# A change to a kernel

A Trainium2 kernel in raw Bass. Each change is traced through the code before it is run; then its result is given, and at the end why.

## The inputs

From the reference program:

~~~python
D_MODEL = 1024
BATCH = 1
SEQ = 2048
DEPTH = 2
EPS = 1e-6
GLA_HEADS = 4
GLA_DK = 64
GLA_DV = 128
GLA_GATE_RANK = 16
GLA_TAU = 16.0
GLA_CHUNK = 64
GLA_WIDTH = GLA_HEADS * GLA_DV
MLA_HEADS = 4
MLA_Q_RANK = 256
MLA_KV_RANK = 128
MLA_NOPE = 128
MLA_ROPE = 64
MLA_V = 128
MLA_QBLOCK = 128
MLA_WIDTH = MLA_HEADS * MLA_V
ROPE_THETA = 10000.0
SG_GROUPS = 8
SG_WIDTH = 2 * D_MODEL
SG_CHUNK = 128
N_EVEN = (DEPTH + 1) // 2
N_ODD = DEPTH // 2
EVEN_SPLITS = (GLA_HEADS * GLA_DK, GLA_HEADS * GLA_DK, GLA_WIDTH, GLA_GATE_RANK, GLA_GATE_RANK, GLA_WIDTH,
               MLA_Q_RANK, MLA_KV_RANK, MLA_ROPE, MLA_WIDTH)
EVEN_IN = sum(EVEN_SPLITS)
ODD_IN = 3 * SG_WIDTH
kernel_name = "hybrid_gla_mla_gmlp_encoder"
_drawn_inputs = setup_inputs
def setup_inputs(seed: int = 0) -> dict:
    key = jax.random.key(seed)
    ks = jax.random.split(key, 32)
    nrm = lambda k, shape, s: jax.random.normal(k, shape, jnp.float32) * s
    gain = lambda k, shape: 1.0 + nrm(k, shape, 0.02)
    D = D_MODEL
    x = nrm(ks[0], (BATCH, SEQ, D), 1.0)
    c = nrm(ks[1], (BATCH, D), 1.0)
    positions = jnp.arange(SEQ, dtype=jnp.int32)[None, :] + jax.random.randint(ks[2], (BATCH, 1), 0, 1024, jnp.int32)
    return {
        "x": x,
        "c": c,
        "positions": positions,
        "w_mod": nrm(ks[3], (DEPTH, D, 3 * D), 0.5 * D ** -0.5),
        "b_mod": nrm(ks[4], (DEPTH, 3 * D), 0.1),
        "g_pre": gain(ks[5], (DEPTH, D)),
        "g_post": gain(ks[6], (DEPTH, D)),
        "w_in_e": nrm(ks[7], (N_EVEN, D, EVEN_IN), D ** -0.5),
        "gla_w_gate_f": nrm(ks[8], (N_EVEN, GLA_GATE_RANK, GLA_HEADS * GLA_DK), GLA_GATE_RANK ** -0.5),
        "gla_b_gate_f": nrm(ks[9], (N_EVEN, GLA_HEADS * GLA_DK), 0.5),
        "gla_w_gate_b": nrm(ks[10], (N_EVEN, GLA_GATE_RANK, GLA_HEADS * GLA_DK), GLA_GATE_RANK ** -0.5),
        "gla_b_gate_b": nrm(ks[11], (N_EVEN, GLA_HEADS * GLA_DK), 0.5),
        "gla_g_norm": gain(ks[12], (N_EVEN, GLA_DV)),
        "mla_g_q": gain(ks[13], (N_EVEN, MLA_Q_RANK)),
        "mla_w_uq": nrm(ks[14], (N_EVEN, MLA_Q_RANK, MLA_HEADS * (MLA_NOPE + MLA_ROPE)), MLA_Q_RANK ** -0.5),
        "mla_g_kv": gain(ks[15], (N_EVEN, MLA_KV_RANK)),
        "mla_w_ukv": nrm(ks[16], (N_EVEN, MLA_KV_RANK, MLA_HEADS * (MLA_NOPE + MLA_V)), MLA_KV_RANK ** -0.5),
        "w_out_e": nrm(ks[17], (N_EVEN, GLA_WIDTH + MLA_WIDTH, D), (GLA_WIDTH + MLA_WIDTH) ** -0.5),
        "w_in_o": nrm(ks[18], (N_ODD, D, ODD_IN), D ** -0.5),
        "sg_g_norm": gain(ks[19], (N_ODD, SG_WIDTH)),
        "sg_b_norm": nrm(ks[20], (N_ODD, SG_WIDTH), 0.02),
        "sg_w_s": nrm(ks[21], (N_ODD, SG_GROUPS, SG_CHUNK, SG_CHUNK), SG_CHUNK ** -0.5),
        "sg_b_s": 1.0 + nrm(ks[22], (N_ODD, SG_GROUPS, SG_CHUNK), 0.1),
        "w_out_o": nrm(ks[23], (N_ODD, SG_WIDTH, D), SG_WIDTH ** -0.5),
    }
def setup_inputs(seed=0):
    import zlib
    import numpy as np
    out = dict(_drawn_inputs(seed))
    spreads = {}
    factors = {'g_pre': 3.381,
     'g_post': 6.079,
     'gla_g_norm': 8.0,
     'mla_g_q': 8.0,
     'mla_g_kv': 8.0,
     'sg_g_norm': 8.0,
     'sg_b_norm': 8.0,
     'sg_b_s': 2.708}
    for name, (base, spread) in spreads.items():
        noise = np.random.default_rng([zlib.crc32(name.encode()), seed]).standard_normal(out[name].shape)
        drawn = base * np.exp(spread * noise) if base else spread * noise
        out[name] = __import__('jax').numpy.asarray(drawn.astype(out[name].dtype))
    for name, factor in factors.items():
        out[name] = (out[name] * factor).astype(out[name].dtype)
    return out
~~~

## The kernel

This version passes the check below. Parts that the changes do not touch are left out, as marked.

~~~python
from contextlib import ExitStack
import numpy as np
import concourse.bass as bass
from concourse import mybir
F32 = mybir.dt.float32
F32R = mybir.dt.float32r
I32 = mybir.dt.int32
ALU = mybir.AluOpType
ACT = mybir.ActivationFunctionType
AX = mybir.AxisListType.X
ds = bass.ds
P = 128
D = 1024
S = 2048
KD = D // P
NT = S // P
# ... lines 17 to 20 left out
MH, NOPE, ROPE, MV = 4, 128, 64, 128
# ... lines 22 to 39 left out
def emit(nc, a, out):
# ... lines 41 to 46 left out
    x1 = scratch("x1", (S, D))
# ... lines 48 to 51 left out
    with ExitStack() as ctx:
# ... lines 53 to 56 left out
        K = 1024
        base = (nc.sbuf_base + 63) // 64 * 64
        ident = at("ident", base, [P, P])
        ones = at("ones", base + 512, [P, P])
        mod_a = at("mod_a", base + 1024, [P, 2, KD])
        mod_b = at("mod_b", base + 1088, [P, 2, KD])
        cvec = at("cvec", base + 1152, [P, KD])
        gpre = at("gpre", base + 1184, [P, 2, KD])
        small = at("small", base + 1248, [P, 80])
        gate = at("gate", base + 1568, [P, 2, D])
        negh = at("negh", base + 1568 + 8 * K, [P, 16])
        zero = at("zero", base + 1632 + 8 * K, [P, 8])
        eps = small[:, 52:53]
        H0 = base + 1664 + 8 * K
        hTh = at("hTh", H0, [P, KD, S], F32R)
        hTl = at("hTl", H0 + 64 * K, [P, KD, S], F32R)
        X0 = H0 + 128 * K
        macc0 = at("macc0", H0 + 36 * K, [P, 2, 2 * D])
        mw0 = at("mw0", H0 + 4 * K, [P, 4, 2 * D])
        whi0 = at("whi0", X0, [P, 2, KD, P], F32R)
        wlo0 = at("wlo0", X0 + 8 * K, [P, 2, KD, P], F32R)
        wraw0 = at("wraw0", X0 + 16 * K, [P, 2, D])
        xt = at("xt", X0 + 24 * K, [P, 2, 4, D])
        pev = at("pev", X0 + 56 * K, [P, 2, 512])
        nt32 = at("nt32", X0 + 60 * K, [P, 4, 512])
        xt4 = at("xt4", H0 + 112 * K, [P, 4, D])
        xt5 = at("xt5", X0, [P, 4, D])
        nt1 = at("nt1", X0 + 58 * K, [P, 4, 512])
        junk1 = at("junk1", X0 + 66 * K, [P, D])
        wraw1 = at("wraw1", X0 + 58 * K, [P, 2, D])
        whi1 = at("whi1", X0, [P, 2, KD, P], F32R)
        wlo1 = at("wlo1", X0 + 8 * K, [P, 2, KD, P], F32R)
        W0, W1 = (wraw0, whi0, wlo0), (wraw1, whi1, wlo1)
        PS = ctx.enter_context(nc.psum_tensor("PS", [P, 8, 512], F32))
        s_const = sem("s_const")
        s_set = sem("s_set")
        s_csl = sem("s_csl")
        def const_load(sp):
            sp.dma_start(cvec[:, :], a["cvec"]).then_inc(s_const, 16)
            sp.dma_start(ident[:, :], a["cst"][:, C_ID:C_ID + P]).then_inc(s_const, 16)
            sp.dma_start(gpre[:, :, :], a["gpre"]).then_inc(s_const, 16)
        def const_pool(pool):
            pool.memset(ones[:, :], 1.0).then_inc(s_set, 1)
            pool.memset(negh[:, :], -0.5).then_inc(s_set, 1)
            pool.memset(zero[:, :], 0.0).then_inc(s_set, 1)
            pool.memset(eps, EPS).then_inc(s_set, 1)
        def const_act(act):
            act.wait_ge(s_const, 48)
# ... lines 105 to 110 stand in the diff
        s_mod = sem("s_mod")
        def mod_rows(sp):
            sp.wait_ge(s_mz, 1)
            sp.dma_start(macc0[0:1, :, 0:D], a["bmod"][0:1, 0:2 * D].rearrange("o (h d) -> o h d", h=2)).then_inc(s_gp, 16)
# ... lines 115 to 150 stand in the diff
        s_xn = sem("s_xn")
        s_tp = sem("s_tp")
        s_hh = sem("s_hh")
        s_hl = sem("s_hl")
        def x_tile(g, t):
            return xt[:, g % 2, t, :] if g < 4 else (xt4 if g == 4 else xt5)[:, t, :]
        def norm_load(sp, l, groups):
            src = a["x"] if l == 0 else x1
            for g in groups:
                q = g % 4
                if l == 0 and g >= 2:
                    sp.wait_ge(s_tp, 8 * (g - 1))
                if g >= 6:
                    sp.wait_ge(s_tp, 8 * g)
                if l:
                    for u in range(2):
                        sp.wait_ge(s_ost[u], 32 * (q + 1))
                dst = xt[:, g % 2, :, :] if l == 0 else (xt4 if g == 4 else xt5)[:, :, :]
                sp.dma_start(dst, src[q * 512:(q + 1) * 512, :].rearrange("(t p) d -> p t d", p=P)
                             ).then_inc(s_x[g % 2], 16)
        s_h32 = [sem("s_h32a"), sem("s_h32d")]
        junk = hTl[:, 6:8, 3 * 512:4 * 512]
        def norm_act_front(act, g):
            act.wait_ge(s_x[g % 2], 16 * (g // 2 + 1))
            for t in range(4):
                n = 4 * g + t
                if n:
                    act.wait_ge(s_sq, n)
                c = 32 + 4 * (g % 2) + t
                act.activation(junk if g < 4 else junk1[:, :].rearrange("p (a b) -> p a b", a=2),
                               x_tile(g, t).rearrange("p (a b) -> p a b", a=2), ACT.Square,
                               accum_out=small[:, c:c + 1]).then_inc(s_sq, 1)
        def h_block(m):
            return (m % 8, slice((m // 8 % 4) * 512, (m // 8 % 4 + 1) * 512))
        def h_bank(m):
            return (2, 3, 6, 7, 4, 5)[m % 32 % 6]
        def nt(l):
            return nt1 if l else nt32
        def norm_act(act, m):
            l, (k, b) = m // 32, h_block(m)
            if m % 32 == 0:
                act.wait_ge(s_mod, 2 * l + 2)
            if k % 2 == 0:
                act.wait_ge(s_tp, m + 1)
                if m >= 4:
                    act.wait_ge(s_hl, m - 3)
                act.activation(nt(l)[:, m % 4, :], PS[:, h_bank(m), :], ACT.Identity, bias=mod_b[:, l, k:k + 1],
                               scale=mod_a[:, l, k:k + 1]).then_inc(s_h32[0], 1)
                act.activation(hTh[:, k, b], PS[:, h_bank(m), :], ACT.Identity, bias=mod_b[:, l, k:k + 1],
# ... lines 200 to 203 left out
        def norm_pool_front(pool, g):
            for p in range(2):
# ... lines 206 to 208 left out
                pool.tensor_scalar(small[:, r], small[:, c], 1.0 / D, EPS, ALU.mult, ALU.add).then_inc(s_rs, 1)
# ... lines 210 to 217 left out
        def norm_dve(dve, g):
            l = g // 4
            for m in range(8 * g, 8 * g + 8, 2):
                k = (m + 1) % 8
                dve.wait_ge(s_tp, m + 2)
                if m % 32 == 0:
                    dve.wait_ge(s_mod, 2 * l + 2)
                if m >= 4:
                    dve.wait_ge(s_hl, m - 2)
                dve.tensor_scalar(nt(l)[:, (m + 1) % 4, :], PS[:, h_bank(m + 1), :], mod_a[:, l, k:k + 1], mod_b[:, l, k:k + 1],
                                  ALU.mult, ALU.add).then_inc(s_h32[1], 1)
# ... lines 229 to 234 left out
        def norm_pe(pe, m):
            g, k = m // 8, m % 8
            if k == 0:
                pe.wait_ge(s_xn, 4 * (g + 1))
            if m % 32 >= 6:
                pe.wait_ge(s_hl, m - 5)
            elif m == 36:
                pe.wait_ge(s_oz, 2 * NT + 4)
            for t in range(4):
                o, x = PS[:, h_bank(m), t * P:(t + 1) * P], x_tile(g, t)[:, k * P:(k + 1) * P]
                mm = pe.transpose(o, x, ident[:, :])
            mm.then_inc(s_tp, 1)
# ... lines 247 to 254 left out
            sp.dma_start(w[0][:, s, :], a[name][ds(2 * i + s, 1), :, :].rearrange("a p f -> p (a f)")
                         ).then_inc(s_wr[s], 16)
        def tile_split(pool, g, h, s, w):
            hi = w[1][:, s, :, :].rearrange("p k c -> p (k c)")
            lo = w[2][:, s, :, :].rearrange("p k c -> p (k c)")
            pool.wait_ge(s_wr[s], (h + 1) * 16)
            pool.wait_ge(s_pb, 15 if isinstance(g, int) and g == 2 else 4 * g + 4)
            pool.tensor_tensor(hi, w[0][:, s, :], zero[:, 0:1].broadcast_to([P, D]), ALU.add).then_inc(s_whi, 1)
            pool.wait_ge(s_whi, g + 1)
            pool.tensor_tensor(lo, w[0][:, s, :], hi.bitcast(F32), ALU.subtract).then_inc(s_wlo, 1)
        def tile_block(pe, s, tb, bank, w, normed=None):
            b = slice(tb * 512, (tb + 1) * 512)
            for k in range(KD):
                if normed is not None:
                    pe.wait_ge(s_hl, normed + k + 1)
                pe.matmul(PS[:, bank, :], w[1][:, s, k, :], hTh[:, k, b], start=(k == 0), stop=False)
                pe.matmul(PS[:, bank, :], w[1][:, s, k, :], hTl[:, k, b], start=False, stop=False)
                mm = pe.matmul(PS[:, bank, :], w[2][:, s, k, :], hTh[:, k, b], start=False, stop=(k == KD - 1))
            mm.then_inc(s_pb, 1)
        NBLK = 4 * N_TILES
        BLOCKS = [(j % 2, j // 2) for j in range(8)] + [(j // 4, j % 4) for j in range(8, NBLK)]
        def proj_load(sp, g):
            tile_load(sp, "wT", g, g // 2, g % 2, W0)
        def proj_split(pool, g):
            tile_split(pool, g, g // 2, g % 2, W0)
        def stored(sp, j):
            sp.wait_ge(s_pst[j % 2], 16 * (j // 2 + 1))
        def proj_store(sp, j):
            g, tb = BLOCKS[j]
            sp.wait_ge(s_pev, j + 1)
            sp.dma_start(projT[g, :, tb * 512:(tb + 1) * 512], pev[:, j % 2, :]).then_inc(s_pst[j % 2], 16)
        def proj_evict(act, j):
            g, tb = BLOCKS[j]
            act.wait_ge(s_pb, 9 + j)
            if j >= 2:
                act.wait_ge(s_pst[j % 2], 16 * (j // 2))
            act.activation(pev[:, j % 2, :], PS[:, j % 2, :], ACT.Silu if g >= T_GZ else ACT.Copy).then_inc(s_pev, 1)
        def proj_block(pe, j):
            g, tb = BLOCKS[j]
            if tb == 0:
                pe.wait_ge(s_wlo, g + 3)
            if j >= 2:
                pe.wait_ge(s_pev, j - 1)
            tile_block(pe, g % 2, tb, j % 2, W0, 8 * tb if j < 8 else None)
        def first_split_act(act, g):
            act.wait_ge(s_wr[g], 16)
            act.activation(whi0[:, g, :, :].rearrange("p k c -> p (k c)"), wraw0[:, g, :], ACT.Copy).then_inc(s_whi, 1)
        def first_split_dve(dve, g):
# ... lines 303 to 321 stand in the diff
                proj_load(sp, g)
            norm_load(sp, 0, (3,))
            for j in range(8):
# ... lines 325 to 334 stand in the diff
                proj_evict(act, 2 * g - 1)
                for k in range(8):
                    norm_act(act, 8 * g + k)
                if g < 3:
                    norm_act_front(act, g + 1)
            proj_evict(act, 6)
            proj_evict(act, 7)
        def start_dve(dve):
# ... lines 343 to 358 stand in the diff
        def start_pool(pool):
            pool.wait_ge(s_const, 48)
            for g in range(4):
# ... lines 362 to 369 stand in the diff
            for j in range(8):
                proj_block(pe, j)
                if j % 2 and j < 7:
                    for k in range(8):
                        norm_pe(pe, 4 * j + 4 + k)
        gb2 = at("gb2", X0 + 69 * K, [P, 4])
        ggn = at("ggn", X0 + 69 * K + 32, [P, 1])
        gtot = at("gtot", X0 + 69 * K + 64, [P, 4, NT])
        gtots = at("gtots", X0 + 69 * K + 320, [P, 4, NT])
        ga = at("ga", X0 + 24 * K, [2 * RANK, S])
        gt1 = at("gt1", X0 + 32 * K, [P, 2, 512])
        greset = at("greset", X0 + 36 * K, [P, 512])
        gw2 = at("gw2", X0 + 38 * K, [2 * RANK, 4 * P])
        gt2 = at("gt2", X0 + 60 * K, [P, 2, 512])
        gcum = at("gcum", X0 + 64 * K, [P, 2, 512])
        s_gc = sem("s_gc")
        s_gm = sem("s_gm")
        s_gl = sem("s_gl")
        s_ga = sem("s_ga")
        s_gmin = sem("s_gmin")
        s_gcum = sem("s_gcum")
        s_gtot = sem("s_gtot")
        s_gst = sem("s_gst")
        NG = 8
        UNITS = [(n, 2 * half + u) for n in (2, 3, 0, 1) for half in range(2) for u in range(2)]
        def gates_load(sp):
            sp.wait_ge(s_tp, 32)
            sp.wait_ge(s_hl, 32)
            for dst, src in ((gw2[:, :], a["w2"]), (gb2[:, :], a["b2"]), (ggn[:, :], a["gnorm"]),
                             (gmask[:, :], a["cst"][:, C_MASK:C_INVF])):
                sp.dma_start(dst, src).then_inc(s_gc, 16)
            stored(sp, 6)
            sp.dma_start(ga[:, :], projT[T_GA, 0:2 * RANK, :]).then_inc(s_gc, 16)
        def gates_store(sp, i):
            for u in range(2):
                n, tb = UNITS[2 * i + u]
                sp.wait_ge(s_gtot, 2 * i + u + 1)
                sp.dma_start(cumT[n, :, tb * 512:(tb + 1) * 512], gcum[:, u, :]).then_inc(s_gst, 16)
        def gates_pe(pe, i):
            if i == 0:
                pe.wait_ge(s_gc, 80)
            if i >= 2:
                pe.wait_ge(s_ga, 6 * (i - 2) + 2)
                pe.wait_ge(s_gmin, 4 * (i - 2) + 2)
            for u in range(2):
                n, tb = UNITS[2 * i + u]
                pe.matmul(PS[:, 2 + 2 * (i % 2) + u, :], gw2[:, n * P:(n + 1) * P], ga[:, tb * 512:(tb + 1) * 512],
                          start=True, stop=True).then_inc(s_gl, 1)
# ... lines 418 to 436 left out
        def gates_dve(dve, i):
# ... lines 438 to 441 left out
            for u in range(2):
                dve.wait_ge(s_ga, 6 * i + u + 1)
                dve.tensor_scalar(gt2[:, u, :], PS[:, bank + u, :], gb2[:, n:n + 1], 0.0, ALU.add, ALU.min).then_inc(s_gmin, 1)
# ... lines 445 to 451 left out
            for u in range(2):
                if n < 2:
                    dve.tensor_tensor_scan(gcum[:, u, :], greset[:, :], gt2[:, u, :], 0.0, ALU.mult, ALU.add).then_inc(s_gcum, 1)
                else:
                    dve.tensor_tensor_scan(gcum[:, u, 1:512], gt2[:, u, 0:511], greset[:, 1:512], 0.0, ALU.add, ALU.mult
                                           ).then_inc(s_gcum, 1)
            dve.wait_ge(s_gcum, 4 * i + 2)
            for u in range(2):
# ... lines 460 to 462 left out
                else:
                    dve.tensor_tensor(tots, gcum[:, u, P - 1:512:P], gt2[:, u, P - 1:512:P], ALU.add).then_inc(s_gcum, 1)
# ... lines 465 to 559 left out
        def level_sums(dve, y):
# ... lines 561 to 568 left out
            dve.tensor_tensor(x[:, :, 0:3 * HB], x[:, :, 0:3 * HB], x[:, :, 3 * HB:6 * HB], ALU.add).then_inc(s_ma, 1)
            dve.wait_ge(s_ma, 5 * y + 1)
            dve.tensor_tensor(x[:, :, 0:HB], x[:, :, 0:HB], x[:, :, HB:2 * HB], ALU.add).then_inc(s_ma, 1)
            dve.tensor_tensor(x[:, :, 2 * HB:3 * HB], x[:, :, 2 * HB:3 * HB], x[:, :, 6 * HB:7 * HB], ALU.add).then_inc(s_ma, 1)
# ... lines 573 to 575 left out
            for b in range(2):
                mine = slice(HB * b, HB * b + HB)
                dve.tensor_tensor(l_att[mine, p, :, mine], x[mine, :, 0:HB], x[mine, :, 2 * HB:3 * HB], ALU.add).then_inc(s_ma, 1)
# ... lines 579 to 649 left out
        def back_state(dve, n):
# ... lines 651 to 654 left out
            for p in range(2):
                dve.scalar_tensor_tensor(st[:, 1 - n % 2, p, :], st[:, n % 2, p, :], gtot[:, 2 + p, NT - 1 - n:NT - n],
                                         PS[:, 6, (2 + p) * DV:(3 + p) * DV], ALU.mult, ALU.add).then_inc(s_bs, 1)
# ... lines 658 to 684 left out
        def proj_sp(sp):
            gates_load(sp)
            for i in range(NG):
                j = 8 + i
                if j % 4 == 0:
                    proj_load(sp, j // 4 + 2)
# ... lines 691 to 693 left out
            proj_load(sp, 6)
# ... lines 695 to 701 left out
            for y in range(NU):
                blocks, n = unit_blocks(y), y - Y_BACK
                for j in blocks:
                    if j % 4 == 0 and j // 4 + 2 < N_TILES:
                        proj_load(sp, j // 4 + 2)
# ... lines 707 to 851 left out
        wqh = at("wqh", M0 + 111 * K, [P, 2, D], F32R)
        wql = at("wql", M0 + 119 * K, [P, 2, D], F32R)
# ... lines 854 to 960 left out
        def rope_store(sp, tb, r):
            sp.wait_ge(s_qd, 6 * tb + 3 * r + 3)
            for h in range(2):
                c = (2 * r + h) * S + tb * 512
                for half in range(2):
                    sp.dma_start(q_all[1, half * ROPE:(half + 1) * ROPE, c:c + 512], rst[h * ROPE:(h + 1) * ROPE, r, :]
# ... lines 967 to 1046 left out
        def lat_dve(dve, t):
# ... lines 1048 to 1059 left out
            if ph == 1 and tb < NB:
                r = slice(4 * tb, 4 * tb + 4)
                dve.wait_ge(s_pss, tb + 1)
                dve.tensor_scalar(rq2[:, 0, r], PS[:, l_bank(0), 0:4], 1.0 / QR / SM_SCALE ** 2, EPS / SM_SCALE ** 2, ALU.mult,
                                  ALU.add).then_inc(s_pr, 1)
                dve.tensor_scalar(rq2[:, 1, r], PS[:, l_bank(0), 4:8], 1.0 / KVR, EPS, ALU.mult, ALU.add).then_inc(s_pr, 1)
# ... lines 1066 to 1069 left out
            if ph == 3 and tb < NB:
# ... lines 1071 to 1076 left out
                dve.tensor_tensor(kr32[:, b], kr32[:, b], krs[:, b], ALU.add).then_inc(s_krd, 1)
# ... lines 1078 to 1082 left out
            if 1 <= t <= NT:
                tb, ph = lat_phase(t)
                r = ph - 3
                if r >= 0:
# ... lines 1087 to 1094 left out
                    dve.tensor_tensor(rst[:, r, :], rst[:, r, :], rsw[:, r, :], ALU.add).then_inc(s_qd, 1)
# ... lines 1096 to 1102 left out
        def lat_angle(pool, tb, k):
# ... lines 1104 to 1121 left out
            elif k == 2:
                pool.tensor_scalar(turn[:, :], ang, float(1 / (2 * np.pi)), magic, ALU.mult, ALU.add).then_inc(s_ang, 1)
            elif k == 3:
                pool.tensor_scalar(turn[:, :], turn[:, :], -magic, None, ALU.add).then_inc(s_ang, 1)
# ... lines 1126 to 1129 left out
            else:
                pool.tensor_tensor(ang, ang, mturned[:, :], ALU.add).then_inc(s_ang, 1)
# ... lines 1132 to 1294 left out
        def main_dve(dve):
# ... lines 1296 to 1309 left out
            def state(t):
# ... lines 1311 to 1314 left out
                for p in range(2):
                    dve.scalar_tensor_tensor(m_st[:, 1 - t % 2, p, :], m_st[:, t % 2, p, :], gtot[:, p, t:t + 1],
                                             PS[:, 7, p * DV:(p + 1) * DV], ALU.mult, ALU.add).then_inc(s_ms, 1)
            def mean(t):
# ... lines 1319 to 1321 left out
                dve.tensor_scalar(ocol[:, t % 2, :], PS[:, n_bank(t), 0:GH], 1.0 / (DK * DV), EPS, ALU.mult, ALU.add
# ... lines 1323 to 1462 left out
        macc1 = at("macc1", M0 + 172 * K, [P, 3 * D])
        mw1 = at("mw1", M0 + 184 * K, [P, 2, 512])
        maccg = at("maccg", M0 + 159 * K, [P, D])
# ... lines 1466 to 1472 left out
            pe.matmul(bank, ckh[:, tok], wvh[:, :], start=True, stop=False)
            pe.matmul(bank, ckl[:, tok], wvh[:, :], start=False, stop=False)
            pe.matmul(bank, ckh[:, tok], wvl[:, :], start=False, stop=True).then_inc(s_kp, 1)
        def piece_act(act, n):
            act.wait_ge(s_kp, n + 1)
            act.activation(mvh[:, :, n * P:(n + 1) * P], PS[:, 6 + n % 2, :].rearrange("p (h c) -> p h c", h=MH), ACT.Copy
                           ).then_inc(s_kh, 1)
        def piece_dve(dve, n):
            if n == 6:
                for u in range(2):
                    dve.wait_ge(s_mst[u], 8 * NT)
            dve.wait_ge(s_kh, n + 1)
            dve.tensor_tensor(mvl[:, :, n * P:(n + 1) * P], PS[:, 6 + n % 2, :].rearrange("p (h c) -> p h c", h=MH),
                              mvh[:, :, n * P:(n + 1) * P].bitcast(F32), ALU.subtract).then_inc(s_kl, 1)
        s_qi = [sem("s_qi0"), sem("s_qi1")]
        s_q = sem("s_q")
        s_S = sem("s_S")
        s_nm = sem("s_nm")
        s_exp = sem("s_exp")
        s_rinv = sem("s_rinv")
        s_dg = sem("s_dg")
        s_T = sem("s_T")
        s_hi = sem("s_hi")
        s_lo = sem("s_lo")
        s_O = sem("s_O")
        s_oe = sem("s_oe")
        s_oa, E_oa = s_bk, NT
        s_mlg = sem("s_mlg")
        s_rb = sem("s_rb")
        s_rz = sem("s_rz")
        s_ast = sem("s_ast")
        NP_ = NT // 2
        def heads(eng, step):
            for h in range(MH):
                step(h, 0)
                with eng.Fori(1, NP_) as i:
                    step(h, i)
        def mod1_start(pool):
            for u in range(2):
                pool.wait_ge(s_qn[u], 32 * NB)
                pool.wait_ge(s_qr[u], 64 * NB)
            pool.wait_ge(s_sin, E_sin + 3 * NB)
            pool.memset(macc1[:, :], 0.0).then_inc(s_mz, 1)
            pool.memset(maccg[:, :], 0.0).then_inc(s_mz, 1)
        def mod1_rows(sp):
            sp.wait_ge(s_mz, 3)
            sp.dma_start(macc1[0:1, :], a["bmod"][1:2, :]).then_inc(s_gp, 16)
# ... lines 1520 to 1536 stand in the diff
                mm = pe.matmul(PS[:, bank, :], ones[:, :], src, start=True, stop=True)
            mm.then_inc(s_mps, 1)
        def mod1_last(pe):
            pe.matmul(PS[:, 4, :], ones[:, :], maccg[:, 512:], start=True, stop=True).then_inc(s_mps, 1)
        def mod1_end(dve):
            mod_end(dve, 1)
            for bank, m, j in ((1, 1, 0), (2, 1, 1), (3, 0, 0), (4, 0, 1)):
                g = gate[:, m, j * 512:(j + 1) * 512]
                if bank == 4:
                    dve.wait_ge(s_mps, 3)
                dve.tensor_tensor(g, PS[:, bank, :], g, ALU.mult).then_inc(s_mod, 1)
        def attn_pe(pe):
            def scores(h, N, u, banks):
                pe.wait_ge(s_q, N * 3 + 9)
                for b in banks:
                    pe.wait_ge(s_exp, N * 4 + b + 1)
                    o, c = PS[:, b, :], blk(b)
                    pe.matmul(o, qsl[:, u, 0, :], ckh[:, c], start=True, stop=False)
                    pe.matmul(o, qsl[:, u, 0, :], ckl[:, c], start=False, stop=False)
                    pe.matmul(o, qsl[:, u, 1, :], ckh[:, c], start=False, stop=False)
                    pe.matmul(o, qsl[:, u, 2, :], krh[:, c], start=False, stop=False)
                    pe.matmul(o, qsl[:, u, 2, :], krl[:, c], start=False, stop=True).then_inc(s_S, 1)
            def turn(N, u, c):
                pe.wait_ge(s_exp, N * 4 + c + 5)
                pe.wait_ge(s_lo, N * 4 + c + 1)
                for j in range(4):
                    mm = pe.transpose(PS[:, 4 + c % 2, j * P:(j + 1) * P], pb_[:, u, (4 * c + j) * P:(4 * c + j + 1) * P],
                                      ident[:, :])
                mm.then_inc(s_T, 1)
            def shares(I):
                pe.wait_ge(s_dg, I * 6 + 12)
                pe.wait_ge(s_rz, I + 1)
                both = ones[:, :].bitcast(F32R)
                pe.matmul(PS[:, 7, 0:2 * P], both, dgh[:, :, :].rearrange("p u c -> p (u c)"), start=True, stop=False)
                pe.matmul(PS[:, 7, 0:2 * P], both, dgl[:, :, :].rearrange("p u c -> p (u c)"), start=False, stop=True
                          ).then_inc(s_rb, 1)
            def values(h, I, c):
                vh, vl = mvh[:, h, :], mvl[:, h, :]
                if c == 0:
                    pe.wait_ge(s_kl, NT)
                    pe.wait_ge(s_oa, I * 2 + (E_oa + 3))
                pe.wait_ge(s_lo, I * 8 + 4 + c + 3)
                for k in range(4 * c, 4 * c + 4):
                    tok = slice(k * P, (k + 1) * P)
                    pe.matmul(PS[:, 6, :], vh[:, tok], pt[:, k, :, :].rearrange("p a q -> p (a q)"), start=(k == 0), stop=False)
                    mm = pe.matmul(PS[:, 6, 0:2 * P], vl[:, tok], pt[:, k, 0, :], start=False, stop=(k == NT - 1))
                mm.then_inc(s_O, 1)
            def step(h, i):
                I = i + h * NP_
# ... lines 1586 to 1641 left out
            for p in range(2):
                for c in (2 * p, 2 * p + 1):
                    turn(MH * NT - 1, 1, c)
                if p:
                    mod1_pe(pe)
                    shares(MH * NP_ - 1)
                values(MH - 1, MH * NP_ - 1, 2 * p)
                if p:
                    mod1_last(pe)
                values(MH - 1, MH * NP_ - 1, 2 * p + 1)
        def attn_act(act):
# ... lines 1653 to 1663 left out
            def step(h, i):
                I = i + h * NP_
# ... lines 1666 to 1703 left out
            for c in range(4):
                his(MH * NT - 1, MH * NP_ - 1, 1, c)
        def attn_dve(dve):
            def maximum(N, i, u, b):
                dve.wait_ge(s_S, N * 4 + b + 9)
                dve.tensor_reduce(mx4[:, u, b:b + 1], PS[:, b, :], AX, ALU.max).then_inc(s_nm, 1)
                if b == 3:
                    dve.wait_ge(s_nm, N * 6 + 4)
                    dve.tensor_reduce(mx1[:, u:u + 1], mx4[:, u, :], AX, ALU.max).then_inc(s_nm, 1)
# ... lines 1713 to 1715 left out
            def sums(N, u):
                dve.wait_ge(s_exp, N * 4 + 8)
                dve.wait_ge(s_dg, N * 3 + 1)
                dve.tensor_reduce(rsm[:, u:u + 1], rs4[:, u, :], AX, ALU.add).then_inc(s_rinv, 1)
# ... lines 1720 to 1730 left out
            def outs(I):
# ... lines 1732 to 1737 left out
                dve.tensor_tensor(ost[:, :], ost[:, :], mzt[:, :], ALU.add).then_inc(s_oe, 1)
            def step(h, i):
                I = i + h * NP_
# ... lines 1741 to 1783 left out
            shared(MH * NP_ - 1)
            mod1_end(dve)
            outs(MH * NP_ - 1)
        def query_split(pool, N, I, u, used=True):
# ... lines 1788 to 1790 left out
            pool.tensor_tensor(qsl[:, u, 0:3:2, :], qraw[:, u, :, :],
                               zero[:, 0:1].unsqueeze(1).broadcast_to([P, 2, P]), ALU.add).then_inc(s_q, 1)
# ... lines 1793 to 1798 left out
        def attn_pool(pool):
            def split(N, I, u):
                query_split(pool, N, I, u)
            def diagonal(N, I, u):
# ... lines 1803 to 1807 left out
                pool.tensor_tensor(dgh[:, u, :], diag[:, u, :], zero[:, 0:1].broadcast_to([P, P]), ALU.add).then_inc(s_dg, 1)
# ... lines 1809 to 1811 left out
            with pool.Fori(0, MH * NP_ - 1) as I:
# ... lines 1813 to 1815 left out
            for u in range(2):
                diagonal(MH * NT - 2 + u, MH * NP_ - 1, u)
        def attn_sp(sp):
# ... lines 1819 to 1832 left out
            def step(h, i, last):
                I = i + h * NP_
# ... lines 1835 to 1840 left out
                elif h:
                    store(h - 1, NP_ - 1, I - 1)
                gates(h, i, I)
            mod1_rows(sp)
            for h in range(MH):
                step(h, 0, False)
                with sp.Fori(1, NP_ - (h == MH - 1)) as i:
                    step(h, i, False)
            step(MH - 1, NP_ - 1, True)
            def last_store():
                store(MH - 1, NP_ - 1, MH * NP_ - 1)
                sp.wait_ge(s_ast, 16 * MH * NP_ + 16)
            return last_store
        OK = (KD, CT)
        O_G = 4
        OF = (2, 1)
        OX = (H0 + 64 * K, X0)
        OL = (24, 32)
        O_W = [dict(h=at("ow_h%d" % l, H0, [P, OK[l], D], F32R), lo=at("ow_l%d" % l, H0 + OK[l] * 4 * K, [P, OK[l], D], F32R),
                    f=at("of_%d" % l, OX[l], [P, OF[l], OK[l], P]), fh=at("of_h%d" % l, OX[l] + 8 * K, [P, 2, OK[l], P], F32R),
                    fl=at("of_l%d" % l, OX[l] + OL[l] * K, [P, 2, OK[l], P], F32R),
                    gh=at("og_h%d" % l, OX[l] + (OL[l] + 8) * K, [P, 2, 512], F32R),
                    gl=at("og_l%d" % l, OX[l] + (OL[l] + 12) * K, [P, 2, 512], F32R),
                    x=at("oxt%d" % l, OX[l] + (40, 48)[l] * K, [P, 2, D]),
                    y=at("oy%d" % l, X0 + (48, 56)[l] * K, [P, 2, D]),
                    wr=at("owr%d" % l, X0 + (60, 24)[l] * K, [P, 2, D]),
                    gr=at("ogr%d" % l, X0 + (56, 64)[l] * K, [P, 2, 512])) for l in range(2)]
        ors = small[:, 48:50]
        ossq = small[:, 50:52]
        s_owr = [sem("s_owr0"), sem("s_owr1")]
        s_owh = sem("s_owh")
        s_owl = sem("s_owl")
        s_of = [sem("s_of0"), sem("s_of1")]
        s_ox = [sem("s_ox0"), sem("s_ox1")]
        s_ofh = sem("s_ofh")
        s_ofl = sem("s_ofl")
        s_ok = sem("s_ok")
        s_om = sem("s_om")
        s_osq = sem("s_osq")
        s_or = sem("s_or")
        s_oz = sem("s_oz")
        s_ost = [sem("s_ost0"), sem("s_ost1")]
        def o_c(l, k):
            return OK[0] * l + k
        def o_f(l, t):
            return (OK[0] + NT - O_G) * l + OK[l] + t - O_G
        def tile_loop(eng, step, last=NT):
            with eng.Fori(O_G // 2 + 1, last // 2) as i:
                for u in range(2):
                    step(i * 2 + u, i, u)
        def out_sp(sp, l, out, between=None, before=None, after=None):
            feat, res, w, o = (mixT, sgT)[l], (a["x"], x1)[l], a[("woe", "woo")[l]], O_W[l]
            def fetch_f(t, u):
                sp.dma_start(o["f"][:, u % OF[l], :, :], feat[:, :, ds(t * P, P)].rearrange("k p c -> p k c")
                             ).then_inc(s_of[u], 16)
            if l == 0:
                sp.wait_ge(s_kp, NT)
# ... lines 1898 to 1904 stand in the diff
                    before()
                if l and k == 5:
                    sp.wait_ge(s_uz, E_uz + 4 * CT + 4)
                    sp.wait_ge(s_ust, E_ust + 16 * CT + 1)
                    fetch_f(4, 0)
                if k >= 2:
                    sp.wait_ge(s_owl, c - 1)
                    sp.wait_ge(s_ofl, o_f(l, O_G) - OK[l] + k - 1)
                    sp.dma_start(o["wr"][:, c % 2, :], w[k]).then_inc(s_owr[c % 2], 16)
                if l:
                    sp.wait_ge(s_ust, E_ust + 16 * k + 17)
                sp.dma_start(o["gr"][:, c % 2, :], feat[k, :, 0:512]).then_inc(s_owr[c % 2], 16)
            def load_f(t, u):
                sp.wait_ge(s_ofl, o_f(l, t) + 1 - OF[l])
                fetch_f(t, u)
            def load_x(t, u):
                sp.wait_ge(s_oz, (NT * l + t) * 2 + 2)
                sp.dma_start(o["x"][:, u, :], res[ds(t * P, P), :]).then_inc(s_ox[u], 16)
            def store(t, u):
                sp.wait_ge(s_oz, (NT * l + t) * 2 + 6)
                sp.dma_start(out[ds(t * P, P), :], o["y"][:, u, :]).then_inc(s_ost[u], 16)
            def step(t, i, u):
                if not isinstance(t, int) or t < NT - 1:
                    load_f(t + 1, 1 - u)
                store(t - 2, u)
                load_x(t, u)
            if l == 0:
                load_f(4, 0)
            load_x(0, 0)
            load_x(1, 1)
            if after:
                after()
            load_f(5, 1)
            for t in range(O_G):
                store(t, t % 2)
                load_x(t + 2, t % 2)
                if t == 1:
                    load_f(6, 0)
            tile_loop(sp, step, NT - 4)
            for t in range(NT - 4, NT):
                step(t, t // 2, t % 2)
                if between and t in (NT - 4, NT - 3):
                    between(t - NT + 4)
            for t in (NT - 2, NT - 1):
                store(t, t % 2)
        def out_act_w(act, l, k):
            o, c = O_W[l], o_c(l, k)
            act.wait_ge(s_owr[c % 2], 32 * (c // 2 + 1))
# ... lines 1953 to 1964 left out
        def out_act(act, l, between=None, after=None):
# ... lines 1966 to 1979 left out
            def squares(t, i, u, bank=None):
# ... lines 1981 to 1984 left out
                act.activation(o["y"][:, u, :], PS[:, b:b + 2, :].rearrange("p b f -> p (b f)"), ACT.Square,
                               scale=D ** -0.5, accum_out=ossq[:, u:u + 1]).then_inc(s_osq, 1)
# ... lines 1987 to 2002 left out
        def out_pool(pool, l, between=None):
# ... lines 2004 to 2013 left out
            def rstd(t, i, u):
                n = NT * l + t
                pool.wait_ge(s_osq, n + 1)
                pool.tensor_tensor(ors[:, u:u + 1], ossq[:, u:u + 1], eps, ALU.add).then_inc(s_or, 1)
# ... lines 2018 to 2033 left out
        def out_dve(dve, l, between=None, after=None):
# ... lines 2035 to 2037 left out
            def tile(t, i, u, bank=None):
# ... lines 2039 to 2044 left out
                dve.tensor_tensor(o["y"][:, u, :], o["y"][:, u, :], o["x"][:, u, :], ALU.add).then_inc(s_oz, 1)
# ... lines 2046 to 2056 left out
        def out_pe(pe, l):
            w = O_W[l]
            if l == 0:
                pe.wait_ge(s_mod, 8)
            for k in range(OK[l]):
# ... lines 2062 to 2064 left out
                for t in range(O_G):
                    if l == 0 and k == 0 and t == 3:
                        pe.wait_ge(s_oa, MH * NP_ * 2 + (E_oa + 3))
# ... lines 2068 to 2070 left out
                    for half in range(2):
                        o, f = PS[:, 2 * t + half, :], slice(half * 512, half * 512 + 512)
# ... lines 2073 to 2081 left out
            def tile(t, u):
# ... lines 2083 to 2088 left out
                for k in range(OK[l]):
                    for half in range(2):
                        o, c = PS[:, 4 * u + half, :], slice(half * 512, half * 512 + 512)
# ... lines 2092 to 2118 left out
        def v_load(sp, n):
            if isinstance(n, int) and n == 0:
                sp.wait_ge(s_mod, 8)
# ... lines 2122 to 2218 left out
        def v_pool(pool):
            pool.wait_ge(s_vs, NT)
            pool.tensor_scalar(vrs[:, :], vmv[:, :, 1], EPS, None, ALU.add).then_inc(s_vs, 1)
            pool.wait_ge(s_vs, NT + 1)
            pool.tensor_tensor(vrs[:, :], vrs[:, :], negh[:, 0:NT], ALU.pow).then_inc(s_vs, 1)
        def v_pe(pe):
# ... lines 2225 to 2243 left out
            for m in range(32, 48):
                norm_pe(pe, m)
            for t in range(NT):
# ... lines 2247 to 2249 left out
                if t in (3, 7):
                    g = t // 4 + 6
                    for m in range(8 * g, 8 * g + 8):
                        norm_pe(pe, m)
# ... lines 2254 to 2339 left out
        def uz_dve(dve):
# ... lines 2341 to 2345 left out
            def pair(grp):
                for half in range(2):
                    c = grp * 2 + half
                    last = isinstance(c, int) and half == 1
                    g = ds(grp * P, P)
                    dve.wait_ge(s_ume, E_ume + c * 4 + 4)
                    dve.scalar_tensor_tensor(sbias[:, :], srow[:, g], sgb[:, ds(c, 1)], sbs[:, g], ALU.mult, ALU.add
# ... lines 2353 to 2355 left out
                    for tb in range(NB):
                        b = slice(tb * 512, (tb + 1) * 512)
                        dve.wait_ge(s_um, E_um + c * 4 + tb + 1)
                        dve.scalar_tensor_tensor(mT[:, b].rearrange("p (t i) -> p t i", t=4),
                                                 PS[:, 4 + tb, :].rearrange("p (t i) -> p t i", t=4), sgg[:, ds(c, 1)],
                                                 sbias[:, :].unsqueeze(1).broadcast_to([P, 4, P]), ALU.mult, ALU.add
# ... lines 2362 to 2377 left out
        def uz_pe(pe):
# ... lines 2379 to 2383 left out
            with pe.Fori(0, CT // 2) as grp:
                for half in range(2):
                    c = grp * 2 + half
# ... lines 2387 to 2420 left out
        def _(pool):
            const_pool(pool)
            pool.sem_inc(s_wlo, 2)
            pool.wait_ge(s_set, 4)
# ... lines 2425 to 2483 left out
def lay_out(x, c, positions, w_mod, b_mod, g_pre, g_post, w_in_e, gla_w_gate_f, gla_b_gate_f,
# ... lines 2485 to 2490 left out
    we = np.concatenate([w_in_e[0], np.zeros((D, 1), f)], axis=1)
# ... lines 2492 to 2514 left out
    return {
        "x": c_(x[0]), "cvec": c_(c[0].reshape(KD, P).T), "pos": c_(positions),
        "wmod": c_(w_mod), "bmod": c_(b_mod), "gpre": c_(g_pre.reshape(2, KD, P).transpose(2, 0, 1)), "gpost": c_(g_post),
# ... lines 2518 to 2521 left out
        "woe": c_(w_out_e[0].reshape(KD, P, D)), "woo": c_(w_out_o[0].reshape(CT, P, D)),
# ... lines 2523 to 2528 left out
def kernel(**inputs):
# ... lines 2530 to 2536 left out
    out = nc.dram_tensor("out", (S, D), F32, kind="ExternalOutput").ap()
    emit(nc, a, out)
    r = _run(nc, [arrays], core_ids=[0])
    return r.results[0]["out"].reshape(1, S, D)
~~~

## The check

Each version is built for the chip and then run in the instruction-level simulator with its race detector on. The run must end, and the outputs must be finite and agree with the reference within bounds. A version can fail by a data race, a semaphore race, a deadlock, NaN or inf, wrong values, a read of memory that it has not written, or a refusal by the build. The simulator fills memory that was never written with NaN and refuses most reads of bytes that still belong to an earlier tile.

## Change 1, to the kernel above

~~~diff
--- before.py
+++ after.py
@@ -105,6 +105,7 @@
             act.activation(cvec[:, :], cvec[:, :], ACT.Silu).then_inc(s_csl, 1)
         s_gp = sem("s_gp")
         s_mw = [sem("s_mw%d" % j) for j in range(4)]
+        s_msh, E_msh = s_csl, 1
         s_mz = sem("s_mz")
         s_macc = sem("s_macc")
         s_mps = sem("s_mps")
@@ -115,36 +116,52 @@
         def gate_rows(sp):
             for l in range(2):
                 sp.dma_start(gate[:, l, :], a["gpost"][l:l + 1, :].broadcast_to([P, D])).then_inc(s_gp, 16)
-        def mod_load(sp, n):
-            half, k = n // KD, n % KD
-            if n >= 4:
-                sp.wait_ge(s_macc, n - 3)
-            sp.dma_start(mw0[:, n % 4, 0:D], a["wmod"][0, k * P:(k + 1) * P, half * D:(half + 1) * D]).then_inc(s_mw[n % 4], 16)
+        def mod_load(sp, k):
+            if k >= 4:
+                sp.wait_ge(s_macc, k - 3)
+                sp.wait_ge(s_msh, E_msh + k - 3)
+            sp.dma_start(mw0[:, k % 4, :], a["wmod"][0, k * P:(k + 1) * P, 0:2 * D]).then_inc(s_mw[k % 4], 16)
         def mod_start(dve):
             dve.memset(macc0[:, :, 0:D], 0.0).then_inc(s_mz, 1)
-        def mod_sum(dve, n):
-            half, k = n // KD, n % KD
-            dve.wait_ge(s_mw[n % 4], 16 * (n // 4 + 1))
-            if n:
-                dve.wait_ge(s_macc, n)
-            acc = macc0[:, half, 0:D]
-            dve.scalar_tensor_tensor(acc, mw0[:, n % 4, 0:D], cvec[:, k:k + 1], acc, ALU.mult, ALU.add).then_inc(s_macc, 1)
+        def mod_sum(dve, k):
+            dve.wait_ge(s_mw[k % 4], 16 * (k // 4 + 1))
+            if k:
+                dve.wait_ge(s_macc, k)
+            acc = macc0[:, 1, 0:D]
+            dve.scalar_tensor_tensor(acc, mw0[:, k % 4, D:2 * D], cvec[:, k:k + 1], acc, ALU.mult, ALU.add).then_inc(s_macc, 1)
         def mod_cols(pe, acc, half):
             for k in range(KD):
                 j = half * KD + k
                 mm = pe.matmul(PS[:, 0, j:j + 1], acc[:, k * P:(k + 1) * P], ones[:, 0:1], start=True, stop=True)
             return mm
+        def shift_row(pe):
+            pe.wait_ge(s_set, 1)
+            pe.wait_ge(s_gp, 16)
+            mod_cols(pe, macc0[:, 0, 0:D], 0)
+        def shift_cols(pe, k):
+            if k == 0:
+                pe.wait_ge(s_csl, 1)
+            pe.wait_ge(s_mw[k % 4], 16 * (k // 4 + 1))
+            for q in range(KD):
+                j = k * KD + q
+                mm = pe.matmul(PS[:, 1, j:j + 1], mw0[:, k % 4, q * P:(q + 1) * P], cvec[:, k:k + 1], start=True, stop=True)
+            mm.then_inc(s_msh, 1)
         def mod_pe(pe):
-            pe.wait_ge(s_set, 1)
-            for half in range(2):
-                pe.wait_ge(s_macc, KD * (half + 1))
-                mm = mod_cols(pe, macc0[:, half, 0:D], half)
+            pe.wait_ge(s_macc, KD)
+            mm = mod_cols(pe, macc0[:, 1, 0:D], 1)
             mm.then_inc(s_mps, 1)
         def mod_end(dve, l):
             dve.wait_ge(s_mps, l + 1)
             dve.scalar_tensor_tensor(mod_a[:, l, :], PS[:, 0, KD:2 * KD], 1.0, gpre[:, l, :], ALU.add, ALU.mult
                                      ).then_inc(s_mod, 1)
-            dve.tensor_copy(mod_b[:, l, :], PS[:, 0, 0:KD]).then_inc(s_mod, 1)
+            if l:
+                dve.tensor_copy(mod_b[:, l, :], PS[:, 0, 0:KD]).then_inc(s_mod, 1)
+            else:
+                dve.tensor_tensor(mod_b[:, l, :], mod_b[:, l, :], PS[:, 0, 0:KD], ALU.add).then_inc(s_mod, 1)
+        def shift_sum(dve):
+            dve.wait_ge(s_msh, E_msh + KD)
+            dve.tensor_reduce(mod_b[:, 0, :], PS[:, 1, 0:KD * KD].rearrange("p (k q) -> p q k", q=KD), AX, ALU.add
+                              ).then_inc(s_msh, 1)
         s_x = [sem("s_x0"), sem("s_x1")]
         s_sq = sem("s_sq")
         s_rs = sem("s_rs")
@@ -303,19 +320,19 @@
             dve.wait_ge(s_whi, g + 1)
             dve.tensor_tensor(wlo0[:, g, :, :].rearrange("p k c -> p (k c)"), wraw0[:, g, :],
                               whi0[:, g, :, :].rearrange("p k c -> p (k c)").bitcast(F32), ALU.subtract).then_inc(s_wlo, 1)
-        MOD_CUT = 12
+        MOD_CUT = 6
         def start_sp(sp):
             const_load(sp)
             mod_rows(sp)
             norm_load(sp, 0, (0,))
-            for n in range(MOD_CUT):
-                mod_load(sp, n)
-            for g in range(2):
-                proj_load(sp, g)
-            for n in range(MOD_CUT, 2 * KD):
-                mod_load(sp, n)
+            for k in range(MOD_CUT):
+                mod_load(sp, k)
+            proj_load(sp, 0)
+            for k in range(MOD_CUT, KD):
+                mod_load(sp, k)
+            proj_load(sp, 1)
             norm_load(sp, 0, (1,))
-            sp.wait_ge(s_macc, 2 * KD)
+            sp.wait_ge(s_macc, KD)
             gate_rows(sp)
             norm_load(sp, 0, (2,))
             for g in range(2, 4):
@@ -325,10 +342,10 @@
                 proj_store(sp, j)
         def start_act(act):
             norm_act_front(act, 0)
-            for g in range(2):
-                first_split_act(act, g)
+            first_split_act(act, 0)
             for m in range(8):
                 norm_act(act, m)
+            first_split_act(act, 1)
             norm_act_front(act, 1)
             for g in range(1, 4):
                 proj_evict(act, 2 * g - 2)
@@ -343,16 +360,17 @@
             mod_start(dve)
             dve.wait_ge(s_csl, 1)
             dve.wait_ge(s_gp, 16)
-            for n in range(2 * KD):
-                mod_sum(dve, n)
-                if n == 4:
+            for k in range(KD):
+                mod_sum(dve, k)
+                if k == 2:
                     norm_dve_scale(dve, 0)
-                if n == MOD_CUT:
+                if k == KD - 2:
                     first_split_dve(dve, 0)
-                if n == MOD_CUT + 1:
-                    first_split_dve(dve, 1)
+            shift_sum(dve)
+            dve.wait_ge(s_msh, E_msh + KD + 1)
             mod_end(dve, 0)
             norm_dve(dve, 0)
+            first_split_dve(dve, 1)
             for g in range(1, 4):
                 norm_dve_scale(dve, g)
                 norm_dve(dve, g)
@@ -362,8 +380,15 @@
                 norm_pool_front(pool, g)
         def start_pe(pe):
             pe.wait_ge(s_const, 48)
-            for m in range(6):
+            shift_row(pe)
+            for k in range(KD // 2):
+                shift_cols(pe, k)
+            for k in range(KD // 2, KD - 1):
+                m = 2 * (k - KD // 2)
                 norm_pe(pe, m)
+                norm_pe(pe, m + 1)
+                shift_cols(pe, k)
+            shift_cols(pe, KD - 1)
             mod_pe(pe)
             for m in range(6, 8):
                 norm_pe(pe, m)
@@ -1520,17 +1545,17 @@
             sp.dma_start(maccg[0:1, :], a["bmod"][0:1, 2 * D:]).then_inc(s_gp, 16)
         def mod1_load(sp, h, i, u):
             l, c = (0, 2 * D + u * 512) if h == MH - 1 else (1, (2 * h + u) * 512)
-            sp.wait_ge(s_macc, i * 2 + (h * NT + u + 2 * KD - 1))
+            sp.wait_ge(s_macc, i * 2 + (h * NT + u + KD - 1))
             sp.dma_start(mw1[:, u, :], a["wmod"][l:l + 1, ds(i * P, P), c:c + 512].rearrange("a p f -> (a p) f")).then_inc(s_mw[u], 16)
         def mod1_sum(dve, h, i, u):
             acc = maccg[:, u * 512:(u + 1) * 512] if h == MH - 1 else macc1[:, (2 * h + u) * 512:(2 * h + u + 1) * 512]
-            dve.wait_ge(s_mw[u], i * 16 + 16 * (h * NP_ + KD // 2 + 1))
-            dve.wait_ge(s_macc, i * 2 + (h * NT + u + 2 * KD - 1))
+            dve.wait_ge(s_mw[u], i * 16 + 16 * (h * NP_ + KD // 4 + 1))
+            dve.wait_ge(s_macc, i * 2 + (h * NT + u + KD - 1))
             if h == 0 and isinstance(i, int) and i == 0 and u == 0:
                 dve.wait_ge(s_gp, 80)
             dve.scalar_tensor_tensor(acc, mw1[:, u, :], cvec[:, ds(i, 1)], acc, ALU.mult, ALU.add).then_inc(s_macc, 1)
         def mod1_pe(pe):
-            pe.wait_ge(s_macc, 2 * KD + MH * NT)
+            pe.wait_ge(s_macc, KD + MH * NT)
             for half in range(2):
                 mod_cols(pe, macc1[:, half * D:(half + 1) * D], half)
             for bank, src in ((1, macc1[:, 2 * D:2 * D + 512]), (2, macc1[:, 2 * D + 512:]), (3, maccg[:, 0:512])):
@@ -1898,7 +1923,7 @@
             for k in range(2):
                 sp.dma_start(o["wr"][:, k, :], w[k]).then_inc(s_owr[k], 16)
             if l == 0:
-                sp.wait_ge(s_macc, 2 * KD + MH * NT)
+                sp.wait_ge(s_macc, KD + MH * NT)
             for k in range(OK[l]):
                 c = o_c(l, k)
                 if k == 2 and before:
~~~

### Trace

1. The diff, in order.
- `s_msh, E_msh = s_csl, 1`: reuses semaphore s_csl for the shift count.
- `mod_load`: 8 loads of [P, 2D] into mw0 slot k%4, was 16 of [P, D]. An s_msh wait is added.
- `mod_sum`: 8 sums into macc0 half 1 only.
- `shift_row`, `shift_cols`: matmuls into bank 0 cols 0..7 and bank 1 cols 0..63.
- `mod_pe`, `mod_end`, `shift_sum`: half 1 only, a reduce of bank 1 into mod_b, and an add of bank 0.
- `start_sp/act/dve/pe`: new order; the second first split moves later.
- `mod1_load/sum/pe`, `out_sp`: s_macc base 16 becomes 8, s_mw base 4 loads becomes 2.

2. The arithmetic. `shift_cols` has stationary `mw0[:, k%4, q*P:(q+1)*P]` and moving `cvec[:, k:k+1]`. Output partition m is the sum over c of w[kP+c, qP+m]·c[kP+c], stored in column k*8+q. k=0 gives columns 0..7, k=3 gives 24..31, k=7 gives 56..63. The reduce reads 0:64 as `p q k` over k and yields [P, 8] in mod_b[:, 0, :]. `shift_row` multiplies macc0 half 0 by ones; that half holds the bias in row 0 and zeros elsewhere, so it gives b[qP+m]. `mod_end` adds it. The scale half reads weight columns D:2D into acc half 1, and PS columns 8..15 feed mod_a as before. Values are right.

3. Are all bytes written before they are read? macc0 half 0: `dve.memset(macc0[:, :, 0:D]...)` covers both halves, then the SP DMA waits s_mz 1 and fills row 0 of both. PE waits `s_gp, 16`, so it sees memset and bias. `ones` is covered by `s_set, 1`, its memset being the first on the Pool queue. cvec after Silu is covered by `pe.wait_ge(s_csl, 1)`. mod_b l=0 is first written by shift_sum, then read after wait 10. Closed.

4. Do start flags in shared banks destroy data? Bank 0 gets cols 0..7 early and 8..15 in mod_pe, all with start=True. The Trainium skill's PSUM page says first_mm clears bits over the bank, not data. No column here is accumulated across matmuls, so losing the bits is harmless. Bank 1 is alike.

5. mw0 now fills whole 8K slots: does it hit something? Slots run H0+4K..12K, 12K..20K, 20K..28K, 28K..36K; macc0 starts at H0+36K, so they only touch. hTh starts at H0 with 8K per k and 2K per block. The new second halves (H0+8K..12K and so on) cover hTh k=1..4, blocks 0 and 1, which the old loads avoided. hTh group 0 is written by ACT from norm_act(0), which waits `s_mod, 2`. s_mod 2 comes from mod_end, after s_msh 9 (all PE reads of mw0) and after s_mps 1, itself after s_macc 8 (all DVE reads). Odd blocks follow on the same ACT queue after that wait, and norm_dve waits s_mod too. junk is in hTl, past H0+64K. Ordered.

6. Slot reuse. Load 4 waits s_macc 1 and s_msh 2: sum 0 and shift 0 done. Load 5 waits 2 and 3. Load 7 waits s_macc 4 and s_msh 5: sum 3 and shift 3 done. The increment is on the last of eight matmuls, and the skill's TensorE page says matmuls complete in program order, so earlier reads are covered. s_mw waits are 16 for k<4 and 32 for k=4..7. The second load of a slot is issued only after both consumers passed their first wait, so two DMAs never share one count in flight.

7. The shared semaphore s_csl. ACT increments to 1. PE waits for 1 before its increments 2..9. DVE's start wait of 1 can only be met first by ACT, since PE's increments follow it causally. shift_sum waits 9, increments to 10, and DVE waits 10. SP waits 2..5 are met by PE only. No wait can be met by a wrong increment in the printed lines. Other users of s_csl in left-out lines cannot be seen.

8. PSUM bank sharing between engines. DVE reads bank 1 in shift_sum. PE meanwhile goes to mod_pe (bank 0) and norm_pe 6, 7 (banks 2, 3). The next PE write of bank 1 is proj_block(1), behind proj_block(0), which waits s_hl 1 and more; block 0's low part needs hTh after s_mod 2. The same chain protects bank 0 in mod_end against proj_block(0). norm_pe 0..5 use banks 2, 3, 6, 7, 4, 5. No collision.

9. Deadlock among the starts? SP: const, bias (s_mz 1), x group 0, loads 0..3, load 4 (macc 1, msh 2), load 5, proj_load(0), load 6 (3, 4), load 7 (4, 5), proj_load(1), x group 1. PE: shift_row, shift_cols 0..3 need only loads 0..3, so load 7's wait is satisfiable. Then norm_pe 0 needs s_xn 4. That comes from the scale step DVE runs after sum 2, which needs ACT squares and the Pool front, neither dependent on later loads. PE then does shift 4, norm 2, 3, shift 5, norm 4, 5, shift 6, shift 7, mod_pe.
DVE: after sum 6, first_split_dve(0) waits s_whi 1. ACT does that split before norm_act(0), and proj_load(0) precedes load 6. Then sum 7, s_msh 9, s_mps 1, s_mod 2. None of these asks for norm_pe 6.

10. The moved second split. ACT runs norm_act 0..7, then first_split_act(1); DVE runs norm_dve(0), then first_split_dve(1) waiting s_whi 2. norm_act 7 depends on norm_dve(0), which precedes the DVE split, so there is no cycle. norm_dve(0) needs s_tp 8; norm_pe 6, 7 need s_hl 1 and 2, which come from blocks 0 and 1. proj_block(0) waits s_wlo 3 (Pool's 2 plus split 0) and proj_block(1) waits 4 (split 1). PE reaches the latter after norm_pe 7, so split 1 can complete. Pool split 2 waits s_pb 15, long after.

11. Same-engine hazards on DVE: mod_sum k waits s_macc k, shift_sum to mod_end waits 10, and the final s_mod is waited by consumers. `tensor_tensor(mod_b, mod_b, PS)` has one PSUM input, within the rule of one. The reduce has one.

12. Later counts. s_macc after start is 8. mod1 item n = 16h+2i+u waits n+7, meaning item n-2 is done (its value is 8+n-1). s_mw[u] stands at 32, and item (h, i) waits 16*(8h+i+3): 48 for the first. mod1_pe and out_sp wait 8+64=72, the total. s_gp: 16+32+32=80, unchanged. SP's gate_rows waits s_macc 8, the new end; it also follows PE's s_gp wait, because load 7 needed shift 3. No printed old base remains.

13. Weighing. No printed fault was found. The riskiest new access is the full-width mw0 slot lying over hTh while PE reads it; `dve.wait_ge(s_msh, E_msh + KD)` before the s_mod increments closes this for PE's reads. The rest of the risk is an unseen use of s_csl or s_macc. The forecast is a pass.

Verdict before the run: it passes the check (chance of passing: 90 in 100).

### Result

The version passed the check.

## Why change 1 passed

A near version failed with a data race:

~~~text
PsumBankConflict: PSUM bank conflict (core 0): DVE READ(PS) and the earlier PE WRITE(PS) both use PSUM bank 0, partitions 0-31, and nothing orders them: the earlier instruction is PE instruction #104 and engine DVE is only synchronized with PE instructions through #96.
Prior Instruction I-9669 :  PE Matmult out=[dt.float32@PS_set+15:[[4096, 128], [1, 1]]] in=[dt.float32@ones_50_set:[[128, 128], [1, 1]], dt.float32@macc0_61_set+2944:[[4096, 128], [1, 128]]] start_tensor_calc=True stop_tensor_calc=True tile_size=(128, 128) tile_position=(0, 0)  update:S[s_mps]++1
[cut]
~~~

From that version to this one:

~~~diff
--- before.py
+++ after.py
@@ -144,6 +144,6 @@
             pe.wait_ge(s_mw[k % 4], 16 * (k // 4 + 1))
             for q in range(KD):
-                j = (k + 2) * KD + q
-                mm = pe.matmul(PS[:, 0, j:j + 1], mw0[:, k % 4, q * P:(q + 1) * P], cvec[:, k:k + 1], start=True, stop=True)
+                j = k * KD + q
+                mm = pe.matmul(PS[:, 1, j:j + 1], mw0[:, k % 4, q * P:(q + 1) * P], cvec[:, k:k + 1], start=True, stop=True)
             mm.then_inc(s_msh, 1)
         def mod_pe(pe):
@@ -161,5 +161,5 @@
         def shift_sum(dve):
             dve.wait_ge(s_msh, E_msh + KD)
-            dve.tensor_reduce(mod_b[:, 0, :], PS[:, 0, 2 * KD:(KD + 2) * KD].rearrange("p (k q) -> p q k", q=KD), AX, ALU.add
+            dve.tensor_reduce(mod_b[:, 0, :], PS[:, 1, 0:KD * KD].rearrange("p (k q) -> p q k", q=KD), AX, ALU.add
                               ).then_inc(s_msh, 1)
         s_x = [sem("s_x0"), sem("s_x1")]
~~~

The weakest place is `shift_sum`. DVE reads the shift products after `dve.wait_ge(s_msh, E_msh + KD)`, which is 9 and covers PE only through the last `shift_cols`. PE does not wait for that DVE read. It goes straight on to `mod_pe`, whose eight matmuls write `PS[:, 0, 8..15]` as soon as `s_macc` is 8.

In the near version the products also lay in bank 0, at columns 16 to 79, so the DVE read and the `mod_pe` writes met in one bank. The message says so: the prior PE matmul reads `macc0_61_set+2944`, writes `PS_set+15` and updates `s_mps`, so it is the last matmul of `mod_pe`. It is PE instruction #104, while DVE is synchronized through #96, eight matmuls earlier. The DVE instruction is not named beyond its read; it is likely the `tensor_reduce`.

Here `j = k * KD + q` with `PS[:, 1, j:j + 1]` puts the products in bank 1, and the reduce reads `PS[:, 1, 0:KD * KD]`. `mod_pe` stays in bank 0, and `mod_end` reads bank 0 only after `s_mps`. The deciding rule is the skill's PSUM page: two engines must be kept apart by bank and quadrant, not by address. The message applies it.

On a chip. No chip run of this version is shown, and a pass in the simulator leaves that open.

The trace in hindsight. The forecast was right. Step 8 decided it: DVE reads bank 1 while "PE meanwhile goes to mod_pe (bank 0) and norm_pe 6, 7 (banks 2, 3)". With `m % 32 % 6`, 6 and 7 do map to banks 2 and 3. Step 13 ranked the mw0 overlap with hTh as riskiest; that is ordered too, but the near version broke at step 8's place.

Recounted: the waits in step 6, n+7 in step 12, 48 for the first `s_mw` wait, 72 and 80 all hold.

Steps 7 and 13 left unseen uses of `s_csl` and `s_macc` open; steps 9 and 10 leaned on partly unprinted norm helpers. The pass settles these for the simulator only.

To carry over. When new matmul results are parked in PSUM for another engine to read, list what PE writes after the semaphore that reader waits on and before PE has passed a wait that covers the read, and check that none of it lies in the same bank and quadrant, even at disjoint columns.
